# A change to a kernel

A Trainium2 kernel in raw Bass. Each change is traced through the code before it is run; then its result is given, and at the end why.

## The inputs

From the reference program:

~~~python
D_MODEL = 2048
BATCH = 1
SEQ = 256
DEPTH = 1
GRID_W = 64
CTX_LEN = 256
Q_BLOCK = 128
HEAD_DIM = 128
BRANCH_W = 512
N_BRANCHES = 4
MIX_W = N_BRANCHES * BRANCH_W
A_HEADS = 4
A_KV_HEADS = 2
B_HEADS = 4
NA_KH = 8
NA_KW = 16
C_HEADS = 4
C_KV_HEADS = 2
WINDOW = 128
D_HEADS = 4
MLA_KV_RANK = 512
MLA_NOPE = 128
MLA_ROPE = 64
MLA_V = 128
MLA_QK = MLA_NOPE + MLA_ROPE
ROPE_THETA = 10000.0
EPS = 1e-6
IN_SPLITS = (
    A_HEADS * HEAD_DIM, A_KV_HEADS * HEAD_DIM, A_KV_HEADS * HEAD_DIM, BRANCH_W,
    B_HEADS * HEAD_DIM, B_HEADS * HEAD_DIM, B_HEADS * HEAD_DIM, BRANCH_W,
    C_HEADS * HEAD_DIM, C_KV_HEADS * HEAD_DIM, C_KV_HEADS * HEAD_DIM, BRANCH_W,
    D_HEADS * MLA_QK, MLA_KV_RANK, MLA_ROPE, BRANCH_W,
)
IN_COLS = sum(IN_SPLITS)
PLE_DIM = 256
SSM_HEAD_DIM = 64
SSM_INNER = D_MODEL
SSM_HEADS = SSM_INNER // SSM_HEAD_DIM
SSM_GROUPS = 4
SSM_STATE = 128
SSM_CONV = 4
SSM_CHUNK = 128
SSM_HPG = SSM_HEADS // SSM_GROUPS
ATT_HEAD_DIM = 64
FFN_CONV = 3
def setup_inputs(seed=0):
    out = dict(first_inputs(seed))
    for name, value in second_inputs(seed + 1).items():
        if name != "x":
            out[name + "_2"] = value
    return out
def setup_inputs(seed=0):
    import zlib
    import numpy as np
    out = dict(_drawn_inputs(seed))
    spreads = {}
    factors = {'ctx': 3.539,
     'norm_g': 8.0,
     'b_ada': 8.0,
     'a_q_g': 8.0,
     'a_k_g': 8.0,
     'b_q_g': 8.0,
     'b_k_g': 8.0,
     'b_rpb': 8.0,
     'c_q_g': 8.0,
     'c_k_g': 8.0,
     'c_sink': 8.0,
     'd_q_g': 8.0,
     'd_k_g': 8.0,
     'd_kv_g': 8.0,
     'd_w_uk': 6.962,
     'attn_norm_g_2': 3.142,
     'conv_b_2': 28.072,
     'd_skip_2': 200.0,
     'ssm_norm_g_2': 37.776,
     'q_norm_g_2': 67.683,
     'k_norm_g_2': 8.0,
     'sinks_2': 200.0,
     'ffn_norm_g_2': 13.317,
     'ffn_conv_b_2': 13.267,
     'ple_norm_g_2': 200.0,
     'ple_post_g_2': 200.0}
    for name, (base, spread) in spreads.items():
        noise = np.random.default_rng([zlib.crc32(name.encode()), seed]).standard_normal(out[name].shape)
        drawn = base * np.exp(spread * noise) if base else spread * noise
        out[name] = __import__('jax').numpy.asarray(drawn.astype(out[name].dtype))
    for name, factor in factors.items():
        out[name] = (out[name] * factor).astype(out[name].dtype)
    return out
~~~

## The kernel

This version passes the check below. Parts that the changes do not touch are left out, as marked.

~~~python
from contextlib import ExitStack
import numpy as np
import concourse.bass as bass
from concourse import mybir
F32 = mybir.dt.float32
FR = mybir.dt.float32r
I32 = mybir.dt.int32
ALU = mybir.AluOpType
ACT = mybir.ActivationFunctionType
AX = mybir.AxisListType.X
P = 128
D = 2048
# ... lines 13 to 62 left out
class Chain:
    def __init__(self, eng, sem):
        self.eng, self.sem, self.n, self.extra = eng, sem, 0, None
# ... lines 66 to 69 left out
    def loop(self, i, per):
        self.extra, self.per, self.start = i * per, per, self.n
    def leave(self, rounds):
        assert self.n - self.start == self.per, (self.n - self.start, self.per)
        self.extra = None
        self.n = self.start + self.per * rounds
def bcast(ap, *dims):
    return ap.to_broadcast([P, *dims])
def build(nc, a, out):
    ctx = ExitStack()
    with ctx:
        BASE = 16512
        def at(name, off, shape, dt=F32):
            return nc.alloc_sbuf_tensor_at(name, list(shape), dt, offset=BASE + 4 * off)
        def sem(name):
            return ctx.enter_context(nc.semaphore(name))
        raw = at("raw", 0, [P, RING, 1024])
        whi = at("whi", 4096, [P, RING, 1024], FR)
# ... lines 88 to 93 stand in the diff
        SEL = at("sel", 52440, [P, 2])
        ST = at("st", 52576, [P, 632])
        H0N = at("x_in", 43008, [P, NT, D])
        CX = at("ctx_in", 20480, [P, NT, D])
        MOD = at("mod_rows", 35840, [P, 2 * D])
        ADA = at("ada_ring", 0, [P, ADA_RING, 1024])
        GW = [at(f"gate_w{i}", o, [P, 1024]) for i, o in enumerate((40960, 47936))]
        GACC = [at(f"gate_acc{i}", o, [P, W]) for i, o in enumerate((41984, 48960, 22528, 25152))]
        JUNK0 = at("junk0", 27648, [P, D])
        CROW = at("crow", 47104, [P, P])
        RPB = at("rpb_rows", 16384, [P, 4, 7, P])
        CE = at("crow_tanh", 47232, [P, P])
# ... lines 106 to 133 left out
        XBC = at("xbc", 31744, [P, 24, 256])
# ... lines 135 to 149 left out
        KC2 = at("const2", 50000, [P, 5 * P])
        FRQ = at("freq", 50640, [P, 8])
        XDEC = at("x_dec", 31744, [P, D])
        PREV = at("prev_t", 33792, [P, D])
        QT2 = at("qt2", 12288, [P, 16, 256])
        KT2 = at("kt2", 31744, [P, 8, 2, 256])
        PR2 = at("probs2", 35840, [P, 2, 512])
        PT2 = at("probs_t2", 36864, [P, 2, 512])
        IDR = at("ident_r", 41984, [P, P], FR)
        MKR = at("swa_mask_r", 42112, [P, 256], FR)
        KDUP = [at(f"k_dup{t}", o, [P, 8, P]) for t, o in enumerate((4096, 7168))]
        JUNK3 = at("junk3", 48128, [P, W])
# ... lines 162 to 167 stand in the diff
        PE_ = at("pe", 37888, [P, NT, D])
        PG = at("ple_gain", 35840, [P, D])
        SG = at("sig", 23040, [P, NT, 512])
        bank = [ctx.enter_context(nc.psum_tensor(f"bank{i}", [P, 512], F32)) for i in range(8)]
        rpb_dram = nc.dram_tensor("rpb_rows_dram", (64, 4 * 7 * P), F32).ap()
        DTR = ST[:, 480:544].rearrange("p (t h) -> p t h", t=NT)
        DT_V, DT_T, DT_L, DT_E, DT, ADT = (S2[:, o:o + 64].rearrange("p (t h) -> p t h", t=NT)
                                           for o in (296, 360, 456, 848 - 64, 520, 584))
        ANG, ANG_K = ST[:, 544:560], ST[:, 560:576]
        ANG_I, ANG2 = ST[:, 576:592].bitcast(I32), ST[:, 576:592]
        ANG_ = ANG.rearrange("p (t f) -> p t f", t=NT)
        SIN, COS = ST[:, 592:608], ST[:, 608:624]
# ... lines 180 to 190 left out
        tile_used = sem("tile_used")
        evac = sem("evac")
# ... lines 193 to 214 left out
        ada_used, mod_out = sem("ada_used"), sem("mod_rows_out")
        gw_in = [sem(f"gate_w_loaded{i}") for i in range(2)]
        gw_used, s_gc, s_gcols, s_ones = sem("gate_w_used"), sem("gate_cols_psum"), sem("gate_cols"), sem("ones_set")
        s_colp, s_cols, s_modc = sem("cols_psum"), sem("cols_ready"), sem("mod_cols_psum")
        s_rpb, s_rpbz, s_tab, s_bm = (sem("rpb_stored"), sem("rpb_rows_loaded"), sem("tables1"), sem("bias_loaded"))
        s_gp, s_gt, s_h = sem("gate_psum"), sem("gate_ready"), sem("h_reloaded")
        s_t5 = sem("tables5")
        s_dt_v, s_dt_a, s_cs = sem("dt_vector"), sem("dt_scalar"), sem("cumsum_psum")
        y_init, s_kz = sem("y_init"), sem("kt2_zero")
        cb_ps, cb_ready = sem("cb_psum"), sem("cb_ready")
        xd_ready, st_ps, st_ready = sem("x_dt_ready"), sem("states_psum"), sem("states_ready")
        yo_ps, yo_done = sem("y_off_psum"), sem("y_off_added")
# ... lines 227 to 232 stand in the diff
                                                    sem("ffn_hi"), sem("ffn_lo"))
        z_done = sem("z_done")
        qk_ready = sem("qk_ready")
        kdup_ready = sem("k_dup_ready")
        seg_in_g = sem("seg_in_gpsimd")
        y_scaled = sem("y_scaled")
        s_bb = sem("mod_cols_ready")
        s_tabh = sem("tables_heads")
        dt_rows, dt_t = sem("dt_rows"), sem("dt_transposed")
        kd_scaled = sem("kd_scaled")
        s_dq = sem("d_query_squares")
        s_mr = sem("swa_mask")
# ... lines 245 to 251 left out
        N_UP, J_UP = N_O2 + 64, J_O2 + 4
        N_DN, J_DN = N_UP + 22 * 8, J_UP + 22
        N_PP, J_PP = N_DN + 4 * 22, J_DN + 4
# ... lines 255 to 258 left out
        def banks_of(j):
            return bank[0:4] if j % 2 == 0 else bank[4:8]
# ... lines 261 to 263 left out
        def ada_tile(n):
            part, i, g = n // 8 % 2, n // 16, n % 8
            return a["w_ada"][256 * g:256 * g + 256, part * D + i * W:part * D + (i + 1) * W]
# ... lines 267 to 270 left out
        GATE_AT = {n: g for g, n in enumerate(8 * jj + i for jj in (1, 4, 5, 8) for i in range(8))}
# ... lines 272 to 295 left out
        for first, jobs in ((N_IN1, IN1_T), (N_KV, KV_T), (N_O1, O1_T),
                            (N_IN2, IN2_T), (N_O2, O2_T), (N_UP, [[(0, 0, 2, 0, W)] * 8] * 22), (N_DN, DN_T),
# ... lines 298 to 351 left out
        XS_GROUPS = [([XBC[:, 4 * k + i, t * P:(t + 1) * P] for i in range(4)], XST[:, t, k * 512:(k + 1) * 512])
                     for t in range(NT) for k in range(4)]
        XS_GROUPS.insert(4, ([XBC[:, 16 + i, 0:P] for i in range(4)], BT[:, :, :]))
# ... lines 355 to 391 left out
        def _(sp):
            def load(n, dst, src, slot, first=False):
# ... lines 394 to 397 left out
                sp.dma_start(dst, src).then_inc(w_in[slot], 16)
# ... lines 399 to 402 left out
            def load_wide(n, k, slot, w, r0, col):
                load(n, raw[:, slot, :].rearrange("p (k n) -> p k n", k=2),
                     w[r0:r0 + 256, bass.ds(col, W)].rearrange("(k p) n -> p k n", p=P), slot)
# ... lines 406 to 425 left out
            with sp.Fori(0, 11) as i:
                for half in range(2):
                    for g in range(8):
                        load_wide(i * 16 + (N_UP + 8 * half + g), 2, (N_UP + g) % RING, a["w_up_2"], 256 * g,
                                  i * W + half * DFF)
            for first, jobs in ((N_DN, DN_T), (N_PP, PP_T), (N_PG, PG_T)):
# ... lines 432 to 436 left out
            for j in range(4):
                sp.wait_ge(evac, J_PG + j + 1)
# ... lines 439 to 442 left out
        def _(g):
# ... lines 444 to 449 left out
            def roots(col, n, size, ready=None):
# ... lines 451 to 456 left out
                own(nc.gpsimd.tensor_scalar(s, s, 1.0 / size, EPS, ALU.mult, ALU.add))
# ... lines 458 to 461 left out
            def roots_h():
# ... lines 463 to 465 left out
                own(nc.gpsimd.tensor_tensor(v[:, :, 0:2], v[:, :, 0:2], v[:, :, 2:4], ALU.add))
                s = ST[:, 40:42]
                own(nc.gpsimd.tensor_tensor(s.rearrange("p (t j) -> p t j", j=1), v[:, :, 0:1], v[:, :, 1:2], ALU.add))
                own(nc.gpsimd.tensor_scalar(s, s, 1.0 / D, EPS, ALU.mult, ALU.add))
# ... lines 470 to 486 left out
            g.wait_ge(tile_used, N_KV)
            for o, name in enumerate(("d_q_g", "d_k_g")):
# ... lines 489 to 559 left out
        def _(act):
            own = Chain(act, a_own)
            def hi(n, slot, size, count):
                act.wait_ge(w_in[slot], count)
                if isinstance(n, int) and n < RING:
                    act.wait_ge(ada_used, 56 + n + 1)
                else:
                    act.wait_ge(tile_used, n - (RING - 1))
                nc.scalar.activation(whi[:, slot, 0:size], raw[:, slot, 0:size], ACT.Copy).then_inc(hi_ready, 1)
# ... lines 569 to 571 left out
            def copy(dst, src):
                return nc.scalar.activation(dst, src, ACT.Copy)
            def phase(first, end, copy_out, later=None, moving=None):
                for n in range(first + 2, end + 2):
# ... lines 576 to 580 left out
                    if n - 2 in LAST:
                        act.wait_ge(tile_used, n - 1)
# ... lines 583 to 589 left out
            def one_round(first, k):
                r, (_, pieces, place) = first + k, ROUNDS[first][k]
                act.wait_ge(tr, r + 1)
                if pieces[0][3] is not None and r % 2 == 1:
# ... lines 594 to 599 left out
                    copy(XH[:, place:place + 512], TMP[:, 1, :]).then_inc(xh_ready, 1)
                    return
                for c0, c1, scale, shift in pieces:
                    dst, src = XH[:, place + c0:place + c1], round_bank(r)[:, c0:c1]
                    if scale is None:
                        ins = copy(dst, src)
                    elif shift is None:
# ... lines 607 to 610 left out
            def job_squares(first, junk):
                def f(j, back):
                    if back != 3:
                        return
                    act.wait_ge(evac, j + 1)
# ... lines 616 to 631 left out
            def groups(first, todo):
                for k, (src, dst) in enumerate(todo, first):
# ... lines 634 to 638 left out
                    copy(dst, b).then_inc(ht_copied, 1)
# ... lines 640 to 650 left out
            def copy_pt(u, buf):
# ... lines 652 to 654 left out
                copy(buf[:, u % 2, :], bank[2 + u % 2][:, :]).then_inc(pt_copied, 1)
# ... lines 656 to 679 left out
            for n in range(N_ADA):
                if n % 8 == 7:
# ... lines 682 to 684 left out
                    copy(MOD[:, col:col + W], ada_bank(j)[:, :]).then_inc(evac, 1)
# ... lines 686 to 694 left out
            def out_in1(j):
# ... lines 696 to 700 left out
                for tt in range(nt):
                    dst = PX[:, tt, c:c + w] if tt < NT else PC[:, tt - NT, pc:pc + w]
                    ins = copy(dst, banks_of(j)[tt][:, 0:w])
                ins.then_inc(evac, 1)
# ... lines 705 to 708 left out
            def later_in1(j, back):
                m = GATE_JOBS.get(j - J_IN1)
                if m and back == 3:
                    act.wait_ge(evac, j + 1)
                    gate_exp(m, 2 + MIX.index(m))
            phase(N_IN1, N_KV, out_in1, later_in1)
            def attend1(m):
# ... lines 716 to 719 left out
                for u in range(u0, u0 + 8):
# ... lines 721 to 723 left out
                    if m == "B" and u - u0 < 4:
# ... lines 725 to 728 left out
                        if u - u0 == 3:
                            act.wait_ge(s_dq, 1)
                            act.sem_inc(sums, 1)
            attend1("A")
            rounds(R_KV)
            def out_kv(j):
                for tt in range(4):
                    b = banks_of(j)[tt]
                    if j == J_KV:
                        ins = copy(kd(tt)[:, :, 0:P], b[:, :].rearrange("p (h d) -> p h d", h=4))
                    else:
                        ins = copy(vd(tt), b[:, :])
                ins.then_inc(evac, 1)
# ... lines 742 to 746 left out
            def gate_rows(j):
                if j == J_O1:
                    for k in range(4):
                        act.wait_ge(s_gp, k + 1)
                        copy(GATE[:, k * W:(k + 1) * W], bank[(2, 3, 6, 7)[k]][:, :]).then_inc(s_gt, 1)
            phase(N_O1, N_IN2, gate_rows, job_squares(J_O1, JUNK), R_O1)
            job_squares(J_O1, JUNK)(J_O1 + 3, 3)
            def out_in2(j):
                c, w, kind = JOBS2[j - J_IN2]
                b = banks_of(j)
                if kind == "N":
                    copy(DTF[0:32, :], b[0][0:32, 0:256]).then_inc(dt_rows, 1)
# ... lines 759 to 766 stand in the diff
                        dst = Z[:, t, c:c + w]
                    elif c < 7200:
                        dst = Q2[:, t, c - 5152:c - 5152 + w]
                    else:
                        dst = KV2[:, t, c - 7200:c - 7200 + w]
                    ins = copy(dst, b[t][:, 0:w])
                ins.then_inc(evac, 1)
            def later_in2(j, back):
                c, w, kind = JOBS2[j - J_IN2]
                if w == 32 and back == 3:
                    act.wait_ge(dt_t, 1)
                    copy(DTR, banks_of(j)[1][:, 0:64].rearrange("p (t h) -> p t h", t=NT)).then_inc(evac, 1)
# ... lines 779 to 787 left out
                if c < 2048 and back == 3:
                    act.wait_ge(evac, j + 1)
# ... lines 790 to 802 left out
            def qk_copy(k):
# ... lines 804 to 810 left out
                if k < 8:
                    copy(Q_GROUPS[k][1], b).then_inc(ht_copied, 1)
                else:
                    g = k - 8
                    copy(KT2[0:64, 2 * g:2 * g + 2, 0, :], b[0:64])
                    copy(KT2[64:128, 2 * g:2 * g + 2, 1, :], b[64:128]).then_inc(ht_copied, 1)
            act.wait_ge(z_done, 4)
            for b in range(16):
# ... lines 819 to 823 left out
                if 1 <= b <= 4:
                    act.wait_ge(st_ps, b)
                    copy(PREV[:, (b - 1) * W:b * W], bank[b - 1][:, :]).then_inc(st_ready, 1)
# ... lines 827 to 830 left out
            copy(IDR[:, :], ID[:, :])
            copy(MKR[:, 0:256], KC2[:, 0:256]).then_inc(s_mr, 1)
# ... lines 833 to 835 left out
                    ins = nc.scalar.activation(TMP[:, 0, :], Y[:, t, g4 * W:(g4 + 1) * W], ACT.Square,
                                               accum_out=ST[:, 120 + 4 * t + g4:121 + 4 * t + g4])
                    if t * 4 + g4 < 7:
                        own(ins)
            ins.then_inc(group_sums, 1)
            def prob2(u):
                t, heads = UNITS2[u - 32]
                prob(u, S64, 256 if t else P, len(heads), True, PR2)
            prob2(32)
            for u in range(32, 56):
                if u + 1 < 56:
                    prob2(u + 1)
# ... lines 848 to 874 stand in the diff
                if j == J_DN and back == 3:
                    one_round(R_PP, 0)
                if j < J_DN + 3:
                    job_squares(J_DN, JUNK3)(j, back)
            phase(N_DN + 2, N_PP, lambda j: None, later_dn)
            job_squares(J_DN, JUNK3)(J_DN + 3, 3)
            def out_pp(j):
                b = banks_of(j)
                c = (j - J_PP) * W
                for t in range(NT):
                    ins = copy(PE_[:, t, c:c + W], b[t][:, :])
                ins.then_inc(evac, 1)
            phase(N_PP, N_PG, out_pp)
            act.wait_ge(evac, J_PG)
            row_squares(PE_, JUNK, 34).then_inc(sums, 1)
            def out_pg(j):
                if j > J_PG:
                    act.wait_ge(evac, j)
                for t in range(NT):
                    ins = nc.scalar.activation(SG[:, t, :], banks_of(j)[t][:, :], ACT.Tanh, scale=0.5)
# ... lines 895 to 897 left out
        def _(dve):
            own = Chain(dve, v_own)
            tt_, ts_, stt = nc.vector.tensor_tensor, nc.vector.tensor_scalar, nc.vector.scalar_tensor_tensor
            def lo(n, slot, size):
# ... lines 902 to 904 left out
                tt_(wlo[:, slot, 0:size], raw[:, slot, 0:size], whi[:, slot, 0:size].bitcast(F32),
# ... lines 906 to 909 left out
            def phase(first, end, copy_out=None, later=None, moving=None):
                for n in range(first + 2, end + 2):
# ... lines 912 to 920 left out
                    if copy_out and n - 2 in LAST:
                        dve.wait_ge(tile_used, n - 1)
# ... lines 923 to 929 left out
            def one_round(first, k):
                r, (_, pieces, place) = first + k, ROUNDS[first][k]
                dve.wait_ge(xh_ready, r + 1)
                if pieces[0][3] is not None and r % 2 == 0:
                    if r >= 2:
                        dve.wait_ge(xl_ready, r - 1)
                    for c0, c1, scale, shift in pieces:
                        ins = ts_(TMP[:, r % 2, c0:c1], round_bank(r)[:, c0:c1], scale, shift, ALU.mult, ALU.add)
                    own(ins)
                if pieces[0][3] is not None:
                    tt_(XL[:, place:place + 512], TMP[:, r % 2, :], XH[:, place:place + 512].bitcast(F32),
                        ALU.subtract).then_inc(xl_ready, 1)
                    return
                for c0, c1, scale, _ in pieces:
                    lo_, hi_ = XL[:, place + c0:place + c1], XH[:, place + c0:place + c1].bitcast(F32)
                    src = round_bank(r)[:, c0:c1]
                    if scale is None:
                        ins = tt_(lo_, src, hi_, ALU.subtract)
# ... lines 948 to 950 left out
            def silu_from_tanh(t, x):
                own(stt(t, t, 1.0, x, ALU.add, ALU.mult))
# ... lines 953 to 959 left out
            def squares(src, col, scratch):
                nh, hd = src.shape[1], src.shape[2]
                q = heads3(scratch[:, 0:nh * hd], nh)
                own(tt_(q, src, src, ALU.mult))
                own(nc.vector.tensor_reduce(ST[:, col:col + nh], q, AX, ALU.add))
            def scale_heads(src, col, gains):
                own(tt_(src, src, per_head(col, src.shape[1], src.shape[2]), ALU.mult))
                h = 0
                for n, gain in gains:
                    ins = tt_(src[:, h:h + n, :], src[:, h:h + n, :], over_heads(gain, n), ALU.mult)
                    h += n
                own(ins)
            def rope(src, cos, sin, tmp):
# ... lines 973 to 976 left out
                tt_(v[0], x1, c, ALU.mult)
                tt_(v[1], x2, s, ALU.mult)
                tt_(v[2], x1, s, ALU.mult)
                own(tt_(v[3], x2, c, ALU.mult))
                tt_(x1, v[0], v[1], ALU.subtract)
                own(tt_(x2, v[2], v[3], ALU.add))
# ... lines 983 to 993 left out
            dve.sem_inc(s_cols, 1)
# ... lines 995 to 999 left out
            def mod_columns(i):
# ... lines 1001 to 1003 left out
                def pair(cols):
                    return cols.rearrange("p (k w) -> p k w", w=1).to_broadcast([P, 4, 2])
                own(tt_(sb, b[:, 0], pair(MCOL_B[:, 16 + 4 * i:20 + 4 * i]), ALU.add))
                tt_(bb, b[:, 1], pair(MCOL_B[:, 4 * i:4 * i + 4]), ALU.add)
                own(stt(sb, sb, 1.0, pair(COLS[:, 4 * i:4 * i + 4]), ALU.add, ALU.mult))
                dve.sem_inc(s_bb, 1)
# ... lines 1010 to 1017 left out
            def gate_tile(g):
                c, k = g // 8, 2 * (g % 8)
                dve.wait_ge(gw_in[g % 2], 16 * (g // 2 + 1))
                for i in range(2):
# ... lines 1022 to 1024 left out
                    else:
                        ins = stt(GACC[c][:, :], w, s, GACC[c][:, :], ALU.mult, ALU.add)
                    own(ins)
                dve.sem_inc(gw_used, 1)
            def gate_columns():
                dve.wait_ge(s_gc, 1)
                own(tt_(GCOLS, bank[7][:, 0:32].rearrange("p (k w) -> p k w", w=2)[:, :, 0], GCOL_B, ALU.add))
                dve.sem_inc(s_gcols, 1)
# ... lines 1033 to 1059 left out
            def negmax(u, nh, width, scale, masked, nsink):
                dve.wait_ge(sc_done, u + 1)
                if masked is not None:
                    cols, mask = masked
                    own(tt_(cols, cols, mask, ALU.add))
# ... lines 1065 to 1070 left out
                tt_(MX[:, u % 4, 0:nh], NM[:, u % 4, 0:nh], nsink, ALU.subtract).then_inc(nm_ready, 1)
            def denominator(u, nh, sink):
                dve.wait_ge(ex_done, u + 1)
                if sink:
                    own(tt_(SM[:, u % 4, 0:nh], SM[:, u % 4, 0:nh], ES[:, u % 4, 0:nh], ALU.add))
# ... lines 1076 to 1105 left out
            def later_in1(j, back):
                jj = j - J_IN1
                if jj in QKV_JOBS:
                    m = QKV_JOBS[jj]
                    if back == 3:
                        if m == "A":
                            dve.wait_ge(s_tabh, 7 * 16)
                        dve.wait_ge(evac, j + 1)
                    if back in (3, 4):
                        head_squares(m, back - 3)
                    if back == 5:
                        head_squares(m, 2)
                        head_squares(m, 3)
                        dve.sem_inc(sums, 1)
# ... lines 1120 to 1125 left out
                    if back == 12:
                        head_scale(m, 2)
                        head_scale(m, 3)
                        dve.sem_inc(hd_ready, 1)
                if jj in GATE_JOBS and back == 5:
                    gate(GATE_JOBS[jj], 2 + MIX.index(GATE_JOBS[jj]))
                if jj == 13:
                    if back == 3:
                        dve.wait_ge(evac, j + 1)
                    if back in (3, 4, 5, 6):
                        squares(heads3(LATENT[back - 3], 1), 36 + back - 3, SQ)
                    if back == 6:
                        dve.sem_inc(sums, 1)
# ... lines 1139 to 1154 left out
            for t in range(NT):
                v = BM[:, t].rearrange("p h r c -> p (h r) c")
                ins = stt(v, v, 1.0 / S128, over_heads(BMK[:, :], 16), ALU.mult, ALU.add)
# ... lines 1158 to 1161 left out
            dve.sem_inc(s_dq, 1)
# ... lines 1163 to 1169 left out
            def heads_d2(k):
# ... lines 1171 to 1175 left out
                if k == 4:
                    dve.sem_inc(hd_ready, 1)
# ... lines 1178 to 1182 left out
            def out_o1(j):
# ... lines 1184 to 1187 left out
                dve.wait_ge(evac, j)
                for t in range(NT):
                    ins = tt_(TMP[:, t, :], banks_of(j)[t][:, :], GATE[:, c:c + W], ALU.mult)
                own(ins)
                ins = tt_(H[:, :, c:c + W], H[:, :, c:c + W], TMP[:, :, :], ALU.add)
                ins.then_inc(evac, 1)
# ... lines 1194 to 1201 left out
            def dt_part(back):
                if back == 3:
                    dve.wait_ge(s_t5, 9 * 16)
                    dve.wait_ge(evac, J_IN2 + 2)
                    own(tt_(DT_V, DTR, S2[:, 0:32].rearrange("p (a h) -> p a h", a=1).to_broadcast([P, NT, 32]),
                            ALU.add))
                    own(ts_(DT_T, DT_V, -1.0, None, ALU.mult))
                    tt_(DT_T, DT_T, DT_V, ALU.min).then_inc(s_dt_v, 1)
# ... lines 1210 to 1213 left out
                if back == 4:
# ... lines 1215 to 1217 left out
                    for part in (6.28125, 0.0019350051879882812, 3.019915981956753e-07):
                        own(stt(ANG, ANG_K, -part, ANG, ALU.mult, ALU.add))
                if back == 5:
                    own(ts_(ANG, ANG, 3.1415925, -3.1415925, ALU.min, ALU.max))
                    own(ts_(ANG2, ANG, -1.0, None, ALU.mult))
                    own(tt_(ANG2, ANG2, ANG, ALU.min))
                    ts_(ANG2, ANG2, float(np.pi / 2), None, ALU.add).then_inc(s_ang, 1)
                if back == 7:
                    dve.wait_ge(s_dt_a, 1)
                    own(stt(DT, DT_V, 0.0, DT_L, ALU.max, ALU.add))
# ... lines 1228 to 1231 left out
            def qk_part(k, j, back):
                heads = [q3[t][:, 8 * k:8 * k + 8, :] if k < 4 else heads3(KV2[:, t, 0:512], 8) for t in range(NT)]
                gain = S2[:, 128:192] if k < 4 else S2[:, 192:256]
                if back == 3:
                    dve.wait_ge(evac, j + 1)
                    for t in range(NT):
                        ins = tt_(heads3(SQ2[:, W * t:W * t + W], 8), heads[t], heads[t], ALU.mult)
                    own(ins)
                if back == 4:
                    nc.vector.tensor_reduce(ST[:, QK2 + 16 * k:QK2 + 16 * k + 16], heads3(SQ2[:, :], 16), AX,
                                            ALU.add).then_inc(sums, 1)
                if back == 6:
                    dve.wait_ge(rstd, 8 + k)
                    for t in range(NT):
                        ins = tt_(heads[t], heads[t], per_head(QK2 + 16 * k + 8 * t, 8, 64), ALU.mult)
                    own(ins)
                if back == 7:
                    for t in range(NT):
                        ins = tt_(heads[t], heads[t], over_heads(gain, 8), ALU.mult)
                    own(ins)
                if back == 8:
# ... lines 1253 to 1256 left out
                    if k == 4:
                        dve.sem_inc(qk_ready, 1)
            def later_in2(j, back):
                c, w, kind = JOBS2[j - J_IN2]
                if w == 32:
                    dt_part(back)
                if 5152 <= c < 7712:
                    qk_part((c - 5152) // W, j, back)
                if c < 2048 and back == 4:
                    dve.wait_ge(se_exp, 6 + c // W)
                    own(silu_from_tanh(ZE[:, :, :], Z[:, :, c:c + W]))
                    dve.sem_inc(z_done, 1)
# ... lines 1269 to 1277 stand in the diff
                            x, y = XBC[:, k, :], CV[:, q % 2, i, :]
                            wt = COLS[:, 128 + (3 - tap) * 24 + k:129 + (3 - tap) * 24 + k]
                            if tap == 0:
                                ins = ts_(y, x, wt, COLS[:, 80 + k:81 + k], ALU.mult, ALU.add)
                            else:
                                ins = stt(y[:, tap:256], x[:, 0:256 - tap], wt, y[:, tap:256], ALU.mult, ALU.add)
                        if tap < 3:
                            own(ins)
                    if back == 5:
                        ins.then_inc(cv_ready, 1)
                if back == 7:
                    dve.wait_ge(cve_ready, q + 1)
                    e = CVE[:, q % 2]
                    own(stt(e, e, 1.0, CV[:, q % 2], ALU.add, ALU.mult))
                    ins = ts_(XBC[:, 4 * q:4 * q + 4, :], e, 0.5, None, ALU.mult)
# ... lines 1293 to 1299 left out
            tt_(DL, CS[:, 64:96], CS[:, 0:32], ALU.subtract).then_inc(s_dt_v, 1)
            tri3 = over_heads(KC2[:, 256:384], 4)
            def seg_rows(b):
# ... lines 1303 to 1305 left out
                tt_(RR[:, b % 2], tri3, b32(ADT[:, t, h0:h0 + 4], P), ALU.mult).then_inc(seg_in, 1)
            seg_rows(0)
            seg_rows(1)
            for t in range(NT):
                dve.wait_ge(cb_ps, t + 1)
                tt_(CBT[:, t], bank[1 + t][:, :].rearrange("p (g l) -> p g l", g=4), tri3,
                    ALU.mult).then_inc(cb_ready, 1)
            later_in2(J_O2 - 1, 4)
            def x_dt(t):
                dve.wait_ge(ht_copied, HT_XS + (4 if t == 0 else 9))
                return tt_(heads3(XDT[:, t, :], 32), heads3(XST[:, t, :], 32), b32(DT[:, t, :]), ALU.mult)
# ... lines 1317 to 1319 left out
            tt_(heads3(XDEC[:, :], 32), heads3(XDT[:, 0, :], 32), b32(DEC), ALU.mult).then_inc(xd_ready, 1)
            def add_y(k):
# ... lines 1322 to 1324 left out
                own(tt_(yv, bank[6 + k % 2][:, :], yv, ALU.add))
                tt_(yv, yv, Z[:, t, g4 * W:(g4 + 1) * W], ALU.mult).then_inc(y_out, 1)
            for b in range(16):
                t, g4 = b // 8, (b % 8) // 2
                dve.wait_ge(seg_e, b + 1)
                tt_(m_ring(b), m_ring(b), over_heads(CBT[:, t, g4, :], 4), ALU.mult).then_inc(m_ready, 1)
# ... lines 1331 to 1335 left out
                if 5 <= b <= 8:
# ... lines 1337 to 1340 left out
                    own(tt_(heads3(YO[:, :], 8), heads3(bank[k][:, :], 8), b32(E1[:, 8 * k:8 * k + 8]), ALU.mult))
                    own(tt_(Y[:, 1, k * W:(k + 1) * W], Y[:, 1, k * W:(k + 1) * W], YO[:, :], ALU.add))
                    dve.sem_inc(yo_done, 1)
# ... lines 1344 to 1350 left out
            def output2(u):
# ... lines 1352 to 1354 left out
                tt_(q3[t][:, heads[0]:heads[0] + nh, :], heads3(bank[4 + u % 2][:, 0:64 * nh], nh),
# ... lines 1356 to 1361 left out
                if u > 32:
                    output2(u - 1)
            output2(55)
            def add_h(first):
                def f(j):
                    c = (j - first) * W
                    for t in range(NT):
                        h = H[:, t, c:c + W]
                        ins = tt_(h, banks_of(j)[t][:, :], h, ALU.add)
                    ins.then_inc(evac, 1)
                return f
            phase(N_O2, N_UP, add_h(J_O2), None, R_O2)
# ... lines 1374 to 1382 stand in the diff
                    return stt(y[:, k:256], x[:, 0:256 - k], wt, y[:, k:256], ALU.mult, ALU.add)
                i = 2 * (part // 2)
                if part % 2 == 0:
                    tap(0, i)
                    own(tap(0, i + 1))
                    tap(1, i)
                else:
# ... lines 1390 to 1402 stand in the diff
                if part == 5:
                    stt(EG[:, :, :], EG[:, :, :], 0.5, AU[:, :, :], ALU.mult, ALU.mult).then_inc(ff_ready, 1)
            def low_product(pair, place):
                dve.wait_ge(ff_hi, pair + 1)
# ... lines 1407 to 1442 stand in the diff
            def later_dn(j, back):
                if j == J_DN and back == 3:
                    one_round(R_PP, 0)
            phase(N_DN + 2, N_PP, add_h(J_DN), later_dn)
            def later_pp(j, back):
                if j == J_PP and back == 3:
                    normalize(H, 40, 15, XN)
            phase(N_PP, N_PG, None, later_pp)
            def out_pg(j):
                c = (j - J_PG) * W
                if j == J_PG:
# ... lines 1454 to 1460 left out
                own(stt(SG[:, :, :], SG[:, :, :], 1.0, PE_[:, :, c:c + W], ALU.add, ALU.mult))
                stt(H[:, :, c:c + W], SG[:, :, :], 0.5, H[:, :, c:c + W], ALU.mult, ALU.add).then_inc(evac, 1)
            phase(N_PG, N_END, out_pg, None, R_PG)
        @block.tensor
        def _(pe):
            mm = nc.tensor.matmul
            def tile(n, slot, body):
                pe.wait_ge(lo_ready, n + 1)
                body().then_inc(tile_used, 1)
            def token_major(b4, nt, t, k0, last, stride, base, width, slot):
                for c in range(t):
                    k = k0 + c
                    wh = whi[:, slot, c * width:(c + 1) * width]
                    wl = wlo[:, slot, c * width:(c + 1) * width]
                    for tt in range(nt):
                        o = base + k * stride + tt * P
                        for i, (x, w) in enumerate(((XL, wh), (XH, wh), (XH, wl))):
                            ins = mm(b4[tt][:, 0:width], x[:, o:o + P], w, start=k == 0 and i == 0,
                                     stop=k == last and i == 2)
                return ins
            def feature_major(b4, t, k0, last, slot):
                for c in range(t):
# ... lines 1483 to 1491 stand in the diff
                    for i, (w, x) in enumerate(((whi, XL), (whi, XH), (wlo, XH))):
                        ins = mm(b[0:32, 0:256], w[:, slot, 32 * k:32 * k + 32], x[:, k * 256:(k + 1) * 256],
                                 start=k == 0 and i == 0, stop=k == KD - 1 and i == 2)
                return ins
            def met_rounds(first, k, normalized):
                for r in ((0, 1, 2) if k == 0 else (k + 2,)):
                    if r < len(ROUNDS[first]):
                        one_round(first, r, normalized)
                if k < len(ROUNDS[first]):
                    pe.wait_ge(xl_ready, first + k + 1)
            def jobs(first, j0, tiles, stride, base=0, kinds=None, nts=None, moving=None, normalized=None):
                n = first
                for jj, job in enumerate(tiles):
                    j = j0 + jj
                    if j >= 2:
                        pe.wait_ge(evac, j - 1)
                    last = sum(t[2] for t in job) - 1
                    k0 = 0
                    for t in job:
# ... lines 1511 to 1518 left out
                        if kinds and kinds[jj] == "N":
                            tile(n, n % RING, lambda: narrow(banks_of(j)[0], n % RING))
                        elif kinds and kinds[jj] == "F":
                            tile(n, n % RING, lambda: feature_major(banks_of(j), t[2], k0, last, n % RING))
                        else:
                            tile(n, n % RING, lambda: token_major(banks_of(j), nts[jj] if nts else NT, t[2], k0, last,
# ... lines 1525 to 1531 left out
                        if n == 8 * 9 + 2:
                            pe.wait_ge(s_ones, 1)
                            pe.wait_ge(gw_used, 32)
                            for k in range(KD):
                                ins = mm(bank[7][:, 2 * k:2 * k + 2], GACC[k // 4][:, (k % 4) * P:(k % 4 + 1) * P], ONES,
                                         start=True, stop=True)
                            ins.then_inc(s_gc, 1)
                        if n == N_O1 + 8:
                            for k in range(KD):
                                ins = mm(bank[(2, 3, 6, 7)[k // 4]][:, (k % 4) * P:(k % 4 + 1) * P],
# ... lines 1542 to 1544 left out
                        if n == N_DN + 22:
                            pe.wait_ge(s_p, 16)
                            one_round(R_PP, 0)
                        if n == N_IN2 + 10:
                            pe.wait_ge(dt_rows, 1)
                            for tt in range(NT):
                                ins = nc.tensor.transpose(banks_of(J_IN2 + 1)[1][:, 32 * tt:32 * tt + 32],
# ... lines 1552 to 1556 left out
            def one_round(first, k, normalized=None):
# ... lines 1558 to 1562 left out
                for i, src in enumerate(sources):
                    ins = nc.tensor.transpose(round_bank(r)[:, i * P:(i + 1) * P], src, ID[:, :])
                ins.then_inc(tr, 1)
            def groups(first, todo):
                for k, (sources, _) in enumerate(todo, first):
                    if k >= 2:
                        pe.wait_ge(ht_copied, k - 1)
                    for i, src in enumerate(sources):
# ... lines 1571 to 1585 left out
            def mod_columns(i):
                pe.wait_ge(evac, 2 * i + 2)
                for k in range(4 * i, 4 * i + 4):
                    for w in range(2):
                        ins = mm(bank[5][:, 256 + 32 * w + 2 * k:258 + 32 * w + 2 * k], MOD[:, (1 - w) * D + k * P:
                                 (1 - w) * D + (k + 1) * P], SEL[:, 0:2], start=True, stop=True)
                ins.then_inc(s_modc, 1)
            for n in range(N_ADA):
                j, slot = n // 8, ada_slot(n)
                if n % 8 == 0 and j >= 2:
                    pe.wait_ge(evac, j - 1)
                pe.wait_ge(ada_in[slot], 16 * (n // ADA_RING + 1))
                for c in range(2):
                    k = 2 * (n % 8) + c
                    q = 32 * (k % 4)
                    ins = mm(ada_bank(j)[q:q + 32, :], CT32[:, k, :], ADA[:, slot, c * W:(c + 1) * W],
# ... lines 1602 to 1616 left out
            def scores1(u):
# ... lines 1618 to 1621 left out
                ins = mm(bank[u % 2][:, :], QT[:, h, t * P:(t + 1) * P], KT[:, j, :], start=True, stop=m != "D")
                if m == "D":
                    ins = mm(bank[u % 2][:, :], QTR[0:64, h, t * P:(t + 1) * P], KTR[0:64, j, :], start=False, stop=True)
                ins.then_inc(sc_done, 1)
            def values1(u):
# ... lines 1627 to 1630 left out
                for blk in range(4):
                    ins = mm(bank[4 + u % 2][:, 0:P], PT[:, u % 2, blk * P:(blk + 1) * P], value1(m, h, blk),
# ... lines 1633 to 1654 left out
            pe.wait_ge(evac, J_O1)
# ... lines 1656 to 1660 left out
            pe.wait_ge(evac, J_IN2)
# ... lines 1662 to 1665 left out
            pe.wait_ge(evac, J_O2 - 1)
            for t in range(NT):
                mm(bank[0][:, 32 * t:32 * t + 32], TRI, ADT[:, t, :], start=True, stop=True)
            mm(bank[0][:, 64:96], ONE, ADT[:, 0, :], start=True, stop=True).then_inc(s_cs, 1)
            for t in range(NT):
                for g in range(4):
                    ins = mm(bank[1 + t][:, g * P:(g + 1) * P], XBC[:, 16 + g, t * P:(t + 1) * P],
                             XBC[:, 20 + g, t * P:(t + 1) * P], start=True, stop=True)
                ins.then_inc(cb_ps, 1)
            pe.wait_ge(evac, J_O2)
            def seg(b):
# ... lines 1677 to 1682 left out
                mm(bank[4 + b % 2][:, :], SLT, RR[:, b % 2].rearrange("p h l -> p (h l)"), start=True,
# ... lines 1684 to 1691 left out
            for b in range(16):
# ... lines 1693 to 1700 left out
                for i in range(4):
                    c = 64 * ((h0 + i) % 8)
                    ins = mm(bank[6 + (b // 2) % 2][:, c:c + 64], m_ring(b)[:, i, :],
                             XDT[:, t, (h0 + i) * 64:(h0 + i + 1) * 64], start=True, stop=True)
                ins.then_inc(y_mm, 1)
                if b < 4:
                    mm(bank[b][:, :], BT[:, b, :], XDEC[:, b * W:(b + 1) * W], start=True, stop=True).then_inc(st_ps, 1)
                elif b < 8:
                    k = b - 4
                    pe.wait_ge(st_ready, k + 1)
                    mm(bank[k][:, :], XBC[:, 20 + k, P:2 * P], PREV[:, k * W:(k + 1) * W], start=True,
                       stop=True).then_inc(yo_ps, 1)
                elif b < 14:
                    for k in (2 * b - 16, 2 * b - 15):
# ... lines 1715 to 1721 left out
                        for i, src in enumerate((Q_GROUPS + K_GROUPS)[k][0]):
# ... lines 1723 to 1725 left out
            def scores2(u):
# ... lines 1727 to 1729 left out
                for i, h in enumerate(heads):
                    mm(bank[u % 2][:, i * w:(i + 1) * w], IDR[:, :], MKR[:, 256 - w:256], start=True, stop=False)
                    ins = mm(bank[u % 2][:, i * w:(i + 1) * w], QT2[:, h // 2, t * P:(t + 1) * P],
                             KT2[:, h // 4, h % 2, 0:w], start=False, stop=True)
                ins.then_inc(sc_done, 1)
            def values2(u):
# ... lines 1736 to 1739 left out
                for i, h in enumerate(heads):
                    for blk in range(nb):
                        c = (i * nb + blk) * P
                        v = 512 + (h // 4) * 64
                        ins = mm(bank[4 + u % 2][:, i * 64:(i + 1) * 64], PT2[:, u % 2, c:c + P],
# ... lines 1745 to 1760 left out
            for k, n in enumerate((128, 128, 96)):
# ... lines 1762 to 1764 left out
            pe.wait_ge(evac, J_UP)
            def up_job(j, n, counted):
                pe.wait_ge(evac, counted(j - 1, 2))
                for g in range(8):
                    if j == J_UP:
                        met_rounds(R_UP, g, 6)
                    tile(counted(n + g, 16), (n + g) % RING,
                         lambda: feature_major(banks_of(j), 2, 2 * g, KD - 1, (n + g) % RING))
            for half in range(2):
                up_job(J_UP + half, N_UP + 8 * half, lambda x, per: x)
            with pe.Fori(0, 10) as i:
                for half in range(2):
                    up_job(J_UP + 2 + half, N_UP + 16 + 8 * half, lambda x, per: i * per + x)
            pe.wait_ge(ff_lo, 10)
            jobs(N_DN, J_DN, DN_T, 256, 4096)
            pe.wait_ge(xl_ready, R_PP + 1)
            jobs(N_PP, J_PP, PP_T, 256, 0)
            pe.wait_ge(evac, J_PP)
            jobs(N_PG, J_PG, PG_T, 256, 4096, moving=R_PG, normalized=10)
def kernel(**inputs):
# ... lines 1785 to 1792 left out
    for name, value in {**inputs, "const": shape_constants()}.items():
# ... lines 1794 to 1796 left out
        elif name in shapes:
# ... lines 1798 to 1805 left out
~~~

## The check

Each version is built for the chip and then run in the instruction-level simulator with its race detector on. The run must end, and the outputs must be finite and agree with the reference within bounds. A version can fail by a data race, a semaphore race, a deadlock, NaN or inf, wrong values, a read of memory that it has not written, or a refusal by the build. The simulator fills memory that was never written with NaN and refuses most reads of bytes that still belong to an earlier tile.

## Change 1, to the kernel above

~~~diff
--- before.py
+++ after.py
@@ -88,6 +88,7 @@
         wlo = at("wlo", 8192, [P, RING, 1024], FR)
         XH = at("xh", 12288, [P, 15360], FR)
         XL = at("xl", 27648, [P, 15360], FR)
+        XHL = at("xhl", 12288, [P, 2, 15360], FR)
         TMP = at("tmp", 51032, [P, 2, 512])
         ID = at("ident", 52056, [P, P])
         COLS = at("cols", 52184, [P, 256])
@@ -162,6 +163,7 @@
         AG = at("acc_g", 47104, [P, 4, 256])
         AU = at("acc_u", 48128, [P, 4, 256])
         EG = at("tanh_g", 49152, [P, 4, 256])
+        UX = at("up_x", 51032, [P, 4, 256])
         FC = at("ffn_cols", 50176, [P, 352])
         FROW = at("ffn_rows", 50528, [P, 3, P])
         PIN = at("p_in", 47104, [P, NT, 256])
@@ -227,6 +229,7 @@
         seg_in, seg_ps, seg_e, m_ready = sem("seg_in"), sem("seg_psum"), sem("seg_exp"), sem("m_ready")
         y_mm, y_out = sem("y_products"), sem("y_added")
         cv_ready, cve_ready = sem("conv_ready"), sem("conv_tanh")
+        low_copied = sem("low_half_copied")
         s_ang, s_sin = sem("angles"), sem("sines")
         s_fc, s_fct, s_fcc = sem("ffn_rows"), sem("ffn_cols_psum"), sem("ffn_cols")
         g_ready, e_ready, ff_ready, ff_hi, ff_lo = (sem("ffn_g"), sem("ffn_exp"), sem("ffn_product"),
@@ -759,8 +762,8 @@
                     return
                 if kind == "F":
                     for i in range(4):
-                        ins = copy(XBC[:, (c - 2048) // P + i, :], b[i][:, 0:256])
-                    ins.then_inc(evac, 1)
+                        ins = copy(XBC[:, (c - 2048) // P + i, :], b[i][:, 256:512])
+                    ins.then_inc(low_copied, 1)
                     return
                 for t in range(NT):
                     if c < 2048:
@@ -848,27 +851,42 @@
                 copy_pt(u, PT2)
             phase(N_O2, N_UP, lambda j: None, job_squares(J_O2, JUNK), R_O2)
             job_squares(J_O2, JUNK)(J_O2 + 3, 3)
+            GB, UB = banks_of(J_UP), banks_of(J_UP + 1)
+            def low_half(b4, used):
+                act.wait_ge(tile_used, used)
+                for f in range(4):
+                    ins = copy(UX[:, f, :], b4[f][:, 256:512])
+                ins.then_inc(low_copied, 1)
             for n in range(N_UP + 2, N_UP + 16):
                 if n < N_UP + 10:
                     one_round(R_UP, n - N_UP - 2)
                 split(n)
-                if n == N_UP + 14:
+                if n == N_UP + 9:
+                    low_half(GB, N_UP + 8)
+                if n == N_UP + 15:
                     act.wait_ge(g_ready, 1)
                     nc.scalar.activation(EG[:, :, :], AG[:, :, :], ACT.Tanh, scale=0.5).then_inc(e_ready, 1)
             with act.Fori(0, 10) as i:
                 for k in range(16):
                     n = N_UP + 16 + k
                     hi(i * 16 + n, n % RING, 1024, i * 64 + 16 * (n // RING + 1))
-                    if k == 7:
+                    if k == 1:
+                        act.wait_ge(g_ready, i + 1)
+                        low_half(UB, i * 16 + (N_UP + 16))
+                    if k == 8:
                         act.wait_ge(ff_ready, i + 1)
                         copy(XH[:, bass.ds(i * 1024 + 4096, 1024)].rearrange("p (c t) -> p c t", c=4),
                              EG[:, :, :]).then_inc(ff_hi, 1)
-                    if k == 14:
+                    if k == 9:
+                        low_half(GB, i * 16 + (N_UP + 24))
+                    if k == 15:
                         act.wait_ge(g_ready, i + 2)
                         act.wait_ge(ff_lo, i + 1)
                         nc.scalar.activation(EG[:, :, :], AG[:, :, :], ACT.Tanh, scale=0.5).then_inc(e_ready, 1)
             for n in range(N_DN, N_DN + 4):
                 split(n)
+                if n == N_DN:
+                    low_half(UB, N_DN)
             act.wait_ge(ff_ready, 11)
             copy(XH[:, 14336:15360].rearrange("p (c t) -> p c t", c=4), EG[:, :, :]).then_inc(ff_hi, 1)
             def later_dn(j, back):
@@ -1269,9 +1287,15 @@
                 if kind != "F":
                     return
                 q = (c - 2048) // W
+                if back == 3:
+                    dve.wait_ge(low_copied, q + 1)
+                    for i in range(4):
+                        x = XBC[:, 4 * q + i, :]
+                        ins = tt_(x, banks_of(j)[i][:, 0:256], x, ALU.add)
+                    own(ins)
+                    dve.sem_inc(evac, 1)
                 if back in (3, 5):
                     i0 = 0 if back == 3 else 2
-                    dve.wait_ge(evac, j + 1)
                     for tap in range(4):
                         for i in range(i0, i0 + 2):
                             k = 4 * q + i
@@ -1374,9 +1398,15 @@
             dve.wait_ge(s_fct, 1)
             nc.vector.tensor_copy(FC[:, 0:352], bank[7][:, 0:352]).then_inc(s_fcc, 1)
             normalize(H, 40, 14, XN)
-            def conv3(b4, acc, chunk, part):
+            def whole(b4, count):
+                dve.wait_ge(low_copied, count)
+                for f in range(4):
+                    ins = tt_(UX[:, f, :], b4[f][:, 0:256], UX[:, f, :], ALU.add)
+                own(ins)
+                dve.sem_inc(evac, 1)
+            def conv3(acc, chunk, part):
                 def tap(k, i):
-                    x, y = b4[i][:, 0:256], acc[:, i, :]
+                    x, y = UX[:, i, :], acc[:, i, :]
                     wt = FC[:, bass.ds(chunk + ((2 - k) * 88 + i), 1)]
                     if k == 0:
                         return ts_(y, x, wt, FC[:, bass.ds(chunk + (264 + i), 1)], ALU.mult, ALU.add)
@@ -1390,13 +1420,11 @@
                     own(tap(1, i + 1))
                     tap(2, i)
                     own(tap(2, i + 1))
-            def after_up(pair, used, b4, part):
-                if part == 0:
-                    dve.wait_ge(tile_used, used)
-                if part < 4:
-                    conv3(b4, AU, pair * 4 + 44, part)
-                if part == 3:
-                    dve.sem_inc(evac, 1)
+            def after_up(pair, part):
+                if part == -1:
+                    whole(UB, 6 + 2 * pair + 2)
+                elif part < 4:
+                    conv3(AU, pair * 4 + 44, part)
                 if part == 4:
                     dve.wait_ge(e_ready, pair + 1)
                     own(stt(EG[:, :, :], EG[:, :, :], 1.0, AG[:, :, :], ALU.add, ALU.mult))
@@ -1407,36 +1435,36 @@
                 sl = bass.ds(place, 1024) if not isinstance(place, int) else slice(place, place + 1024)
                 tt_(XL[:, sl].rearrange("p (c t) -> p c t", c=4), EG[:, :, :],
                     XH[:, sl].bitcast(F32).rearrange("p (c t) -> p c t", c=4), ALU.subtract).then_inc(ff_lo, 1)
-            def after_gate(pair, used, b4, part):
-                if part == 0:
-                    dve.wait_ge(tile_used, used)
-                conv3(b4, AG, pair * 4, part)
+            def after_gate(pair, part):
+                if part == -1:
+                    whole(GB, 6 + 2 * pair + 1)
+                    return
+                conv3(AG, pair * 4, part)
                 if part == 3:
                     dve.sem_inc(g_ready, 1)
-                    dve.sem_inc(evac, 1)
             dve.wait_ge(s_fcc, 1)
             GB, UB = banks_of(J_UP), banks_of(J_UP + 1)
             for n in range(N_UP + 2, N_UP + 16):
                 if n < N_UP + 10:
                     one_round(R_UP, n - N_UP - 2)
                 split(n)
-                if 9 <= n - N_UP <= 12:
-                    after_gate(0, N_UP + 8, GB, n - N_UP - 9)
+                if 9 <= n - N_UP <= 13:
+                    after_gate(0, n - N_UP - 10)
             with dve.Fori(0, 10) as i:
-                own.loop(i, 13)
+                own.loop(i, 15)
                 for k in range(16):
                     n = N_UP + 16 + k
                     lo(i * 16 + n, n % RING, 1024)
-                    if 1 <= k <= 6:
-                        after_up(i, i * 16 + (N_UP + 16), UB, k - 1)
+                    if 1 <= k <= 7:
+                        after_up(i, k - 2)
                     if k == 8:
                         low_product(i, i * 1024 + 4096)
-                    if 9 <= k <= 12:
-                        after_gate(i + 1, i * 16 + (N_UP + 24), GB, k - 9)
+                    if 9 <= k <= 13:
+                        after_gate(i + 1, k - 10)
             own.leave(10)
             split(N_DN)
-            for part in range(6):
-                after_up(10, N_DN, UB, part)
+            for part in range(-1, 6):
+                after_up(10, part)
                 if part in (1, 3, 4):
                     split(N_DN + 1 + (1, 3, 4).index(part))
             low_product(10, 14336)
@@ -1483,9 +1511,10 @@
                     k = k0 + c
                     for f in range(4):
                         o = c * W + f * P
-                        for i, (w, x) in enumerate(((whi, XL), (whi, XH), (wlo, XH))):
-                            ins = mm(b4[f][:, 0:256], w[:, slot, o:o + P], x[:, k * 256:(k + 1) * 256],
-                                     start=k == 0 and i == 0, stop=k == last and i == 2)
+                        mm(b4[f][:, :].rearrange("p (s n) -> p s n", s=2), whi[:, slot, o:o + P],
+                           XHL[:, :, k * 256:(k + 1) * 256], start=k == 0, stop=False)
+                        ins = mm(b4[f][:, 256:512], wlo[:, slot, o:o + P], XH[:, k * 256:(k + 1) * 256],
+                                 start=False, stop=k == last)
                 return ins
             def narrow(b, slot):
                 for k in range(KD):
~~~

### Trace

1. The hunks, in order.
- Names: XHL at word 12288, [P,2,15360] FR, over XH (12288..27648) and XL (27648..43008). UX at word 51032, [P,4,256], over TMP [P,2,512]. New semaphore `low_copied`.
- ScalarE `out_in2`, kind F: copies columns 256:512 of four banks into XBC and increments `low_copied`, no longer `evac`.
- ScalarE FFN: `low_half` copies columns 256:512 into UX. The Tanh moves from n=N_UP+14 to +15 and from k=14 to 15; the `ff_hi` copy moves from k=7 to 8.
- VectorE `later_in2`: at back 3 adds columns 0:256 to XBC and increments `evac`.
- VectorE FFN: `whole` adds into UX and increments `evac`; `conv3` reads UX; parts start at -1; `own.loop` goes from 13 to 15.
- TensorE `feature_major`: one 512-wide matmul over XL and XH, plus a 256-wide one onto columns 256:512.

2. Layout. XHL[:,0] is XH and XHL[:,1] is XL, since 12288+15360=27648. The moving operand is [P,2,256], its half step 15360 elements, below the 32768 that the Trainium skill's SBUF page reports failing a 16-bit field. The output view [P,2,256] is 512 fp32, one 2 KiB bank, and 512 moving columns is the limit. Columns 0:256 hold whi·XH; columns 256:512 hold whi·XL and then wlo·XH. Their sum is the old three products.

3. Accumulation flags. At k=0 the wide matmul has start=True: it clears the bank's bits and writes all 512 columns. The narrow one has start=False and adds on 256:512, where the bits are now set. Columns 0:256 never get stop=True; the last wide matmul has stop=False. Does a later read of them break something? On chip, `last_mm` has no observable effect (PSUM page), and the final stop falls only on 256:512. A simulator that follows written-bits is described for writing, not stop; the printed lines give no check on an unfinished group. This remains a small uncertainty.

4. XBC path. XBC is at 31744..37888, inside XL (27648..43008). The input to IN2 uses x[:, k*256...] for k below 16, 4096 words: base 0 of XH and XL gives XL 27648..31744. XBC starts exactly at 31744, so the added writes do not touch operands. ScalarE writes XBC, `low_copied` counts q+1, VectorE adds in place. F jobs run at c=2048+512q, q=0..5, so six counts; `whole(GB, 6+2*pair+1)` matches.

5. Does the ScalarE copy wait for the matmul? In the phase, `if n - 2 in LAST: act.wait_ge(tile_used, n - 1)` precedes copy-out. VectorE adds after `low_copied`, and `own(ins)` followed by `dve.sem_inc(evac, 1)`: own waits on the completion, as its other uses suggest (body left out). Then `evac` is sent after ScalarE's read (implied by `low_copied`) and VectorE's. Bank collision: the ScalarE copy finishes before the VectorE read. For i=0..3, separate adds read different banks, and `low_copied` comes with the last copy; ScalarE is in order.

6. Timing of `evac` for F. It formerly rose at back 2; it now rises at VectorE back 3. Does ScalarE or VectorE wait on `evac` earlier? TensorE waits `evac, j-1` before job j, so job j+2 waits for j. Back 3 of job j happens after lo of tile last+3, which is in job j+1: available without job j+2. Each F job and the job after it have 8 tiles; fine. Wait for order mixing: `evac` is one counter incremented by ScalarE for other jobs. The next job's evac comes at its own back 2, eight tiles later. Can ScalarE reach job j+1's copy-out and increment `evac` before VectorE does job j's? ScalarE waits `tile_used` for job j+1's last tile, which needs `lo_ready` of that tile, and VectorE issues that lo after its back 3 at last+3. lo of n=last+8 is later in VectorE program order than the evac increment at last+3. Ordered. For the narrow job (one or few tiles, `w == 32`, "N"), tiles N_IN2+8 or so: its copy goes to `dt_rows`, and evac is raised from `later_in2` back 3. If F followed directly by N with few tiles, order could matter, but the transpose at n=N_IN2+10 into `banks_of(J_IN2 + 1)` places N second after the first job. JOBS2 is left out; `J_IN2 + 2` is awaited by `dt_part`, so jobs 0 and 1. Whether job 0 is of kind F is not shown. If it were, its last tile is N_IN2+7 and back 3 lies at iteration 7+3; N's evac needs `dt_t`, later on. No conflict.

7. The last F job. `later_in2(J_O2 - 1, 4)` stands after the phase, and `pe.wait_ge(evac, J_O2 - 1)`, then cb products reading XBC 16.., then `pe.wait_ge(evac, J_O2)`. Lines 1293-1299 are left out. The last job J_O2-1 is a c<2048 z job by that call's back 4 with `z_done`, so no F job is last.

8. conv reads after the add. At back 3, `own(ins)` waits before tap 0 reads x. Back 5 reads x on the same queue later. At back 7 XBC is rewritten from CVE after `cve_ready`. In order.

9. UX aliasing TMP. TMP is used by `one_round` with `pieces[0][3] is not None` (shift). For R_UP rounds: ScalarE and VectorE run rounds for n<N_UP+10, that is n-N_UP-2 = 0..7. At n=N_UP+9 the list order is `one_round(R_UP, 7)`, `split`, then `low_half`. Do the R_UP rounds use TMP? TensorE's `met_rounds` caps at len(ROUNDS[first]); eight rounds. Round 7 on ScalarE, if odd and shifted: it writes TMP[:,1], then XH; VectorE reads TMP[:, r%2] for XL. Then ScalarE `low_half` writes UX after `tile_used >= N_UP+8`. That count requires all 8 gate tiles, whose last waits `xl_ready, R_UP+8` (met_rounds k=7), so VectorE's TMP read is complete. Closed by that wait. Moreover n=N_UP+9 allows no deadlock: tile N_UP+7 needs round 7 and lo N_UP+7, both earlier.

10. UX exchange in the FFN. Gate 0: low_half(GB) at ScalarE N_UP+9, `low_copied`=7. VectorE at n=N_UP+9: part -1, `whole(GB, 7)`, after split(N_UP+9). Convs at +10..+13, `g_ready` at +13. ScalarE Tanh at +15 waits `g_ready` 1. Loop i=0: k=1 waits `g_ready` 1 then `tile_used` N_UP+16, writes UX: VectorE's conv reads of UX are done if `sem_inc(g_ready)` follows an own; part 3 ends `own(tap(2, i + 1))`. VectorE k=1: part -1, `whole(UB, 8)`. Parts 0..3 at k=2..5, 4 at 6, 5 at 7. `ff_ready`=1 at k=7. ScalarE k=8 waits `ff_ready` i+1: VectorE at k=7 needs lo(k=7), which needs hi k=7, issued before. Good. VectorE low_product at k=8 waits `ff_hi`, produced at ScalarE k=8 after hi 8. Good.

11. ScalarE k=9: low_half(GB, N_UP+24+16i) writes UX. Which wait covers VectorE's UB conv reads? `ff_ready` i+1 at k=8 follows part 3. Closed. `tile_used` N_UP+24 needs tiles k=0..7, whose hi and lo come before; TensorE's gate job waits `evac` counted(j-1). For j=J_UP+2: evac ≥ J_UP+1, gate 0's, at N_UP+9; for up j=J_UP+3: evac J_UP+2, from `whole(UB)` at k=1, needed by tile k=8. The up job 0 (J_UP+1) needs evac J_UP. Good. Slot depth: hi waits `tile_used` n-3 for RING=4 and the loop hi at k=1 needs tile n-3; low_half at k=1 needs all tiles below N_UP+16, whose lo are earlier. No cycle.

12. Chain count. Per trip: whole 1; conv3 in old code contributed, with old total 13 = 2 convs×c + part 4 own 1; c=6 gives 12+1=13. New: 13+2=15. Correct. `whole` before loop counts straight. After the loop, UB is low-halved at n=N_DN after split; ScalarE there lacks a `g_ready` wait. The Tanh at k=15, i=9 waited `g_ready` 11, covering gate 10's UX reads. `whole(UB, 6+20+2)` = 28; low_copied total is 6+22=28. VectorE waits tile through `low_copied`. ScalarE waits tile_used N_DN: needs lo N_DN-1 only. Good.

13. EG at k=15: Tanh waits `g_ready` i+2, set at VectorE k=13, and `ff_lo` i+1 at k=8. AG is rewritten at k=10 next, after part 4 at k=6 has read it. AU is written at k=2 after part 5 at k=7 of the trip before. Fine. Next e_ready wait at VectorE k=6 needs ScalarE k=15 earlier. Fine.

14. DN phase: R_PP rounds come after part 5, and UX readers are VectorE in order. The TMP uses in `out_o1` and in ScalarE's squares of `Y` precede. XHL at k<16 stays within XH words 0..4096; the FFN result goes to place 4096+, so no overlap with the moving reads.

15. Race trackers and reuse of PSUM: start at the next gate job overwrites columns 0:512 after `evac`, whose VectorE increment follows both readers. For DN after UP, `jobs(N_DN, ...)` waits evac j-1; J_DN-2 and J_DN-1 are both raised by `whole`.

16. The forecast is a pass. The riskiest access is ScalarE's write of UX over TMP and the previous half; it is closed by `act.wait_ge(g_ready, i + 1)`, by the `ff_ready` wait at k=8 and by the `xl_ready` wait behind `tile_used`. The residue is the columns left without stop, and omitted lines.

Verdict before the run: it passes the check (chance of passing: 80 in 100).

### Result

The version read memory that it had not written, or went out of bounds.

~~~text
RuntimeError: Attempt to read data for sbuf tensor xhl_54 (id: 11) accessed memory that's potentially conflicting with
  - xh_52 (line 83, 
~~~

## Trying a fix

The message refuses a read through `xhl_54` of bytes conflicting with `xh_52`; its text is cut after "line 83". `XHL` is a third allocation at word 12288 over `XH` and `XL`. Every printed write of the operands goes through `XH` or `XL`, for instance `copy(XH[:, place:place + 512], TMP[:, 1, :])`; nothing writes through `XHL`. The wide matmul's `XHL[:, :, k * 256:(k + 1) * 256]` therefore reads bytes still owned by another tensor, although the addresses agree: 12288 + 15360 = 27648. The change's added `XHL = at(...)` set it off. A repair must put writers and readers on one allocation. Making `XH` and `XL` views of `XHL` at their definitions covers every use at once. `UX` is written and read under its own name, so it lacks this slip.

~~~diff
--- before.py
+++ after.py
@@ -87,7 +87,6 @@
         whi = at("whi", 4096, [P, RING, 1024], FR)
         wlo = at("wlo", 8192, [P, RING, 1024], FR)
-        XH = at("xh", 12288, [P, 15360], FR)
-        XL = at("xl", 27648, [P, 15360], FR)
         XHL = at("xhl", 12288, [P, 2, 15360], FR)
+        XH, XL = XHL[:, 0, :], XHL[:, 1, :]
         TMP = at("tmp", 51032, [P, 2, 512])
         ID = at("ident", 52056, [P, P])
~~~

Both halves now belong to one tensor, so the wide read finds bytes written under its own name, at unchanged addresses and counts. Three risks remain: the views must accept `bass.ds` and `bitcast` as the allocations did; tensors lying between the two 256-word runs must not count as read; and columns 0:256 still end without `stop=True`, which the earlier failure may have hidden. The ownership fault itself should be gone, so a pass is more likely than not. Chance of passing: 70 in 100.

The patched version passed the check.

The run confirms that one allocation behind the three names removes the refusal; the views accept the printed slices, and the columns left without a stop are not refused. The patched version was not run on a chip. Addresses, values and waits are as before, so the patch only quiets the check while the program does the same. It adds no order and gives up no part of the change; the printed code shows no other place that needs mending.

## Why change 1 failed

The deciding rule comes from the check's text: the simulator refuses most reads of bytes that still belong to an earlier tile, and the message shows that equal addresses under another name do not carry ownership. Before the change the three products read `XH` and `XL` by the names that wrote them.

On a chip only the checker objects: the bytes are the slices that the old products read, and `met_rounds` still waits for `xl_ready`.

The trace in hindsight. Step 2 went wrong. It wrote "XHL[:,0] is XH and XHL[:,1] is XL, since 12288+15360=27648" and took equal addresses as enough, without asking which name wrote those bytes. The three separate `at(...)` calls, together with the printed rule on bytes of an earlier tile, were enough to raise that question.

Step 9 examined the other new alias, `UX` over `TMP`. That one is safe for ownership because `low_half` writes `UX` itself before `whole` and `conv3` read it; the same test on `XHL` fails.

Step 14 is incomplete: "XHL at k<16 stays within XH words 0..4096" omits the second half, which reads `XL` at words 27648 to 31744. Its conclusion of no overlap still holds, since the low product is written to `XL` from place 4096, word 31744, upward.

Step 16 forecast a pass and called `UX` the riskiest access; the forecast is false, and the read through `XHL` is what was refused. Step 3's concern about columns without a stop is no fault here: the patched version keeps that matmul and passed the check, and the Trainium skill's PSUM page gives `last_mm` no observable effect.

To carry over. When a change adds a second allocation at the address of existing tensors and reads through it, find, before each read, a write under that new name that comes after the last write of those bytes under the old names; in this simulator matching addresses do not carry ownership, whereas views of one tensor do.
